# A change to a kernel

A Trainium2 kernel in raw Bass. Each change is traced through the code before it is run; then its result is given, and at the end why.

## The inputs

From the reference program:

~~~python
D_MODEL = 2048
BATCH = 1
SEQ = 256
DEPTH = 4
N_MIXERS = 3
ROPE_THETA = 10000.0
EPS = 1e-6
NEG = -1e30
DA_QK_DIM = 128
DA_V_DIM = 2 * DA_QK_DIM
DA_HEADS = D_MODEL // DA_V_DIM
DA_WIDTH = DA_HEADS * DA_V_DIM
DA_QBLOCK = 128
DA_IN = 2 * DA_HEADS * DA_QK_DIM * 2 + DA_WIDTH + DA_WIDTH
SW_HEAD_DIM = 64
SW_Q_HEADS = D_MODEL // SW_HEAD_DIM
SW_KV_HEADS = SW_Q_HEADS // 8
SW_GROUP = SW_Q_HEADS // SW_KV_HEADS
SW_WIDTH = SW_Q_HEADS * SW_HEAD_DIM
WINDOW = 128
SW_IN = SW_WIDTH + 2 * SW_KV_HEADS * SW_HEAD_DIM + SW_WIDTH
ML_HEADS = 8
ML_V_DIM = D_MODEL // ML_HEADS
ML_QK_DIM = ML_V_DIM // 2
ML_WIDTH = ML_HEADS * ML_V_DIM
ML_CHUNK = 64
ML_IN = 2 * ML_HEADS * ML_QK_DIM + ML_WIDTH + ML_WIDTH + 2 * ML_HEADS + ML_WIDTH
N_A = (DEPTH + 2) // 3
N_B = (DEPTH + 1) // 3
N_C = DEPTH // 3
kernel_name = "hybrid_diffattn_swa_sink_mlstm_gated"
_drawn_inputs = setup_inputs
def setup_inputs(seed: int = 0) -> dict:
    key = jax.random.key(seed)
    ks = jax.random.split(key, 16)
    f32 = jnp.float32
    nrm = lambda k, shape, s: jax.random.normal(k, shape, f32) * s
    x = jax.random.normal(ks[0], (BATCH, SEQ, D_MODEL), f32)
    positions = jnp.broadcast_to(jnp.arange(SEQ, dtype=jnp.int32), (BATCH, SEQ))
    norm_g = 1.0 + nrm(ks[1], (DEPTH, D_MODEL), 0.02)
    final_g = 1.0 + nrm(ks[2], (D_MODEL,), 0.02)
    da_w_in = nrm(ks[3], (N_A, D_MODEL, DA_IN), D_MODEL ** -0.5)
    da_w_out = nrm(ks[4], (N_A, DA_WIDTH, D_MODEL), DA_WIDTH ** -0.5)
    da_lambda = nrm(ks[5], (N_A, 4, DA_QK_DIM), 0.1)
    da_subln_g = 1.0 + nrm(ks[6], (N_A, DA_V_DIM), 0.02)
    sw_w_in = nrm(ks[7], (N_B, D_MODEL, SW_IN), D_MODEL ** -0.5)
    sw_w_out = nrm(ks[8], (N_B, SW_WIDTH, D_MODEL), SW_WIDTH ** -0.5)
    sw_sinks = nrm(ks[9], (N_B, SW_Q_HEADS), 0.5)
    ml_w_in = nrm(ks[10], (N_C, D_MODEL, ML_IN), D_MODEL ** -0.5)
    ib = nrm(ks[11], (N_C, ML_HEADS), 0.1)
    fb = 3.0 + nrm(ks[12], (N_C, ML_HEADS), 0.5)
    ml_b_gates = jnp.concatenate([ib, fb], axis=-1)
    ml_w_out = nrm(ks[13], (N_C, ML_WIDTH, D_MODEL), ML_WIDTH ** -0.5)
    ml_norm_g = 1.0 + nrm(ks[14], (N_C, ML_V_DIM), 0.02)
    return {"x": x, "positions": positions, "norm_g": norm_g, "final_g": final_g,
            "da_w_in": da_w_in, "da_w_out": da_w_out, "da_lambda": da_lambda, "da_subln_g": da_subln_g,
            "sw_w_in": sw_w_in, "sw_w_out": sw_w_out, "sw_sinks": sw_sinks,
            "ml_w_in": ml_w_in, "ml_b_gates": ml_b_gates, "ml_w_out": ml_w_out, "ml_norm_g": ml_norm_g}
def setup_inputs(seed=0):
    import zlib
    import numpy as np
    out = dict(_drawn_inputs(seed))
    spreads = {}
    factors = {'final_g': 2.766, 'da_subln_g': 4.482, 'sw_sinks': 5.723, 'ml_norm_g': 8.0}
    for name, (base, spread) in spreads.items():
        noise = np.random.default_rng([zlib.crc32(name.encode()), seed]).standard_normal(out[name].shape)
        drawn = base * np.exp(spread * noise) if base else spread * noise
        out[name] = __import__('jax').numpy.asarray(drawn.astype(out[name].dtype))
    for name, factor in factors.items():
        out[name] = (out[name] * factor).astype(out[name].dtype)
    return out
~~~

## The kernel

This version passes the check below. Parts that the changes do not touch are left out, as marked.

~~~python
import math
from contextlib import ExitStack
import numpy as np
import concourse.bass as bass
from concourse import mybir
P = 128
F32 = mybir.dt.float32
F32R = mybir.dt.float32r
I32 = mybir.dt.int32
ALU = mybir.AluOpType
ACT = mybir.ActivationFunctionType
AX_X = mybir.AxisListType.X
D = 2048
S = 256
T = S // P
KC = D // P
JW = 512
PAIRS = KC // 2
RING = 8
LAG = 4
ITERS = 4
# ... lines 22 to 25 left out
LAYERS = [("da", 0), ("sw", 0), ("ml", 0), ("da", 1)]
NL = len(LAYERS)
HEAD_JOBS = {"da": 0, "sw": 1, "ml": 0}
ITER_JOBS = {"da": 4, "sw": 2, "ml": 4}
ITER_EMPTIED_BY = {"da": ["act", "act", "dve", "dve"], "sw": ["act", "dve"], "ml": ["act", "dve", "act", "dve"]}
OUT_JOBS = D // JW
BLK = 3 * P
OUT_ORDER = ([(0, p) for p in range(6)] + [(1, p) for p in range(6)] + [(0, 6), (0, 7), (1, 6), (1, 7)]
             + [(n, p) for n in (2, 3) for p in range(PAIRS)])
X_SUM, X_TURN, X_TOTAL, X_END = (18, 20, 27, 35), 33, 37, (14, 16, 24, 32)
X_WRITE, X_READ = (22, 24, 31, 39), (24, 26, 33, 41)
# ... lines 37 to 55 stand in the diff
    "x_sq":      ((0, 0, 8), (0, 0, 8), (0, 0, 8), (0, 0, 8)),
    "roped":     ((0, 0, 0), (0, 4, 0), (2, 2, 0), (0, 0, 0)),
    "k_hi":      ((0, 0, 0), (0, 0, 0), (4, 0, 0), (0, 0, 0)),
    "sink_set":  ((0, 0, 0), (0, 0, 0), (0, 1, 0), (0, 0, 0)),
    "v_staged":  ((0, 0, 0), (0, 0, 0), (0, 1, 0), (0, 0, 0)),
# ... lines 61 to 67 stand in the diff
    "g_scaled":  ((0, 0, 0), (0, 0, 0), (0, 2, 0), (0, 0, 0)),
    "x_turned":  ((0, 0, 0), (0, 0, 4), (0, 0, 3), (0, 0, 4)),
# ... lines 70 to 91 left out
KINDS = ("start", "da", "sw", "ml")
# ... lines 93 to 96 left out
        at, n = {}, 0
        for l, kind in enumerate(kinds):
# ... lines 99 to 108 left out
def in_iter(l, name, i, n):
    head, per, _ = _counts(l, name)
    return i * per + (BASE[name][l] + head + n)
def in_out(l, name, n):
    head, per, _ = _counts(l, name)
    return BASE[name][l] + head + per * ITERS + n
def _jobs():
    first, loop, out, by = [], [], [], []
    for kind, _ in LAYERS:
# ... lines 118 to 124 left out
JOB0, LOOP0, OUT0, EMPTIED_BY = _jobs()
# ... lines 126 to 139 left out
    def wait(self, but=0):
        self.eng.wait_ge(self.sem, self.more + self.n - but)
    def enter(self, i, per):
        self.at, self.per = self.n, per
# ... lines 144 to 152 left out
class Place:
    def __init__(self, l, phase, i, idx):
        self.l, self.kind, self.phase, self.i, self.idx = l, LAYERS[l][0], phase, i, idx
        self.period = PAIRS * ITER_JOBS[self.kind]
        self.first = isinstance(i, int)
        self.start = l == 0 and phase == "iter" and self.first
    def due(self, when):
        if self.phase == "iter" and when == self.idx:
            return self.i
        if self.phase == "iter" and when == self.idx + self.period and not self.first:
            return self.i - 1
        if self.phase == "out" and when == self.idx + self.period:
            return ITERS - 1
        return None
    def x_due(self, places):
        if self.phase == "out":
            return (self.l, places.index(self.idx)) if self.idx in places else None
        if self.phase == "iter" and not self.first or self.l == 0:
            return None
        at = PAIRS * OUT_JOBS + self.idx + (PAIRS * HEAD_JOBS[self.kind] if self.phase == "iter" else 0)
        return (self.l - 1, places.index(at)) if at in places else None
# ... lines 174 to 176 left out
    kind = LAYERS[l][0]
# ... lines 178 to 194 left out
def build(nc, x, positions, norm_g, final_g, da_w_in, da_w_out, da_lambda, da_subln_g, sw_w_in, sw_w_out,
          sw_sinks, ml_w_in, ml_b_gates, ml_w_out, ml_norm_g, freqs, out):
    ctx = ExitStack()
    with ctx:
        def sb(name, shape, dt=F32):
            return ctx.enter_context(nc.sbuf_tensor(name, shape, dt))
        def sem(name):
            return ctx.enter_context(nc.semaphore(name))
# ... lines 203 to 209 left out
        qs, gs = (sb(n, [P, T, JW]) for n in ("qs", "gs"))
        shared = sb("shared", [P, D])
        ks = shared[:, 0:T * JW].rearrange("p (t n) -> p t n", t=T)
# ... lines 213 to 217 left out
        th = sb("th", [P, T, JW])
# ... lines 219 to 230 left out
        rows = sb("rows", [P, P])
# ... lines 232 to 257 left out
        with ExitStack() as place:
            q0, k0 = (place.enter_context(nc.sbuf_tensor(n, [P, 4, P], F32)) for n in ("q0", "k0"))
            q1_hi, q1_lo = (place.enter_context(nc.sbuf_tensor(n, [P, 4, P], F32R)) for n in ("q1_hi", "q1_lo"))
            kT_hi, kT_lo = (place.enter_context(nc.sbuf_tensor(n, [P, 4, S], F32R)) for n in ("kT_hi", "kT_lo"))
# ... lines 262 to 265 left out
        picks, m_split = sb("picks", [P, 8, P], F32R), sb("m_split", [P, S], F32R)
        fold = sb("fold", [32, 16])
        k_groups = k_all[:].rearrange("p (c a) t x n -> p a c t x n", a=2)
        def k_part(half, a, x):
# ... lines 270 to 277 stand in the diff
                            for own, other in ((p_hi, v_hi), (p_lo, v_lo)))
        v_both = v_hi[:, 2 * BLK:2 * BLK + 2 * P].rearrange("p (t n) -> p t n", t=T)
        th_rows = th[:].rearrange("p t (c n) -> p (t c) n", c=2)
        def q_part(hi, b, a):
            at = 64 * (a if hi else 1 - a)
            return q_split[at:at + 64].rearrange("p (b c a) n -> p b a c n", b=2, a=2)[:, b, a]
        def turned(b):
            return tp[b][:].rearrange("p (c n) -> p c n", c=2)
        def q_turned(b, a):
            return tp[b][64 * a:64 * a + 64, :].rearrange("p (c n) -> p c n", c=2)
        vs_row, gs_row = scr_flat[0:8], gs[0:8].rearrange("p t n -> p (t n)")
        o_blocks = scr_flat[:, 4 * BLK:4 * BLK + T * JW].rearrange("p (t j n) -> p t j n", t=T, j=4)
        o_dram = nc.dram_tensor("o_turning", (P, T * JW), F32, kind="Internal").ap()
# ... lines 291 to 296 stand in the diff
                    gs[:].rearrange("p t (j n) -> p t j n", j=4)]
        x_landed = [th, qs]
        def x_chunk(n, c):
# ... lines 300 to 305 stand in the diff
        RUN = T * (PAD + P)
# ... lines 307 to 309 left out
        def bank(name):
            return ctx.enter_context(nc.psum_tensor(name, [P, 512], F32))
        acc = [[bank(f"acc{b}{t}") for t in range(T)] for b in range(2)]
        tp = [bank(f"tp{b}") for b in range(2)]
        sc = [bank(f"sc{b}") for b in range(2)]
# ... lines 315 to 322 left out
        full = {n: sem(n + "_full") for n in ("tp_0", "tp_1", "sc_0", "sc_1")}
        free = {n: sem(n + "_free") for n in ("tp_0", "tp_1", "sc_0", "sc_1")}
        sig = {n: sem(n) for n in COUNTS if n not in full}
# ... lines 326 to 337 left out
        def wait_emptied(eng, l, j, i=0):
            who, value = emptied(l, j, i)
            eng.wait_ge(act_emptied if who == "act" else dve_emptied, value)
# ... lines 341 to 348 left out
        def _(sp):
# ... lines 350 to 366 left out
            def load_x0(c):
                cols = slice(S * c, S * c + S)
                sp.dma_start(xres[:, :, cols], x[0, :, cols].rearrange("(t p) n -> p t n", p=P)).then_inc(x0_in[c], 16)
            load_x0(0)
            def load_small():
                def small(dst, src):
                    sp.dma_start(dst, src).then_inc(small_in, 16)
# ... lines 374 to 376 left out
                small(scr_flat[:, 0:1024],
# ... lines 378 to 408 stand in the diff
                    s = q % PAIRS
# ... lines 410 to 417 stand in the diff
            def load(w, col, J, pair_of=0, also=None):
                for p in range(PAIRS):
                    s = p
                    sp.wait_ge(pairs_done, PAIRS * J + p + 1 - PAIRS)
                    rows_of = w[P * 2 * p:P * 2 * p + 2 * P, :].rearrange("(k p) n -> p k n", p=P)
                    if pair_of:
                        half = JW // 2
                        for a, arrived in enumerate((raw_half, raw_full)):
                            sp.dma_start(raw[:, 2 * s:2 * s + 2, half * a:half * a + half],
                                         rows_of[:, :, bass.ds(col + pair_of * a, half)]).then_inc(arrived[s], 16)
                    else:
                        sp.dma_start(raw[:, 2 * s:2 * s + 2, :], rows_of[:, :, bass.ds(col, JW)])\
                          .then_inc(raw_full[s], 16)
                    if also:
                        also(p)
            for l, (kind, n) in enumerate(LAYERS):
                w_in = {"da": da_w_in, "sw": sw_w_in, "ml": ml_w_in}[kind][n]
                w_out = {"da": da_w_out, "sw": sw_w_out, "ml": ml_w_out}[kind][n]
# ... lines 436 to 464 stand in the diff
                load_out(w_out, l)
            for t in range(T):
                rows_t = slice(P * t, P * t + P)
                sp.wait_ge(y_ready, 3 * t + 1)
                sp.dma_start(out[0, rows_t, 0:JW], xres[:, t, 0:JW]).then_inc(stored, 16)
                sp.wait_ge(y_act, 2 * t + 1)
                sp.dma_start(out[0, rows_t, JW:2 * JW], xres[:, t, JW:2 * JW]).then_inc(stored, 16)
                sp.wait_ge(y_ready, 3 * t + 3)
                sp.dma_start(out[0, rows_t, 3 * JW:], qs[:, t, :]).then_inc(stored, 16)
            sp.wait_ge(stored, 16 * 4 * T)
# ... lines 475 to 531 left out
        def _(act):
# ... lines 533 to 602 left out
            def v_evac(l, J, i, b, dst, heads=None):
                act.wait_ge(pairs_done, PAIRS * (J + 1))
                act.wait_ge(rstd_ready, 2 * l + 2)
                for t in range(T):
                    src = acc[b][t][:]
                    if heads:
                        src = src.rearrange("p (h n) -> p h n", h=heads)
# ... lines 610 to 617 left out
            def take(dst, name, b_ap, index):
                act.wait_ge(full[name], index + 1)
                act.activation(dst, b_ap, ACT.Copy).then_inc(free[name], 1)
            def exps(l, i, m, slot):
                scale = (128 if LAYERS[l][0] == "da" else 64) ** -0.5
                act.wait_ge(sig["neg_max"], in_iter(l, "neg_max", i, m + 1))
                for t in range(T):
                    cols = slice(0, P) if t == 0 else slice(P, BLK)
                    act.activation(scr[:, slot, cols], scr[:, slot, cols], ACT.Exp, bias=neg_max_t[:, slot, t:t + 1],
                                   scale=scale, accum_out=exp_sum[:, slot, t:t + 1]).then_inc(sig["exp_done"], 1)
            def squares(l, i, h, scale=None):
# ... lines 629 to 635 stand in the diff
                        act.wait_ge(sig["ssq_done"], value)
                    act.activation(junk_o[:], ml_values(h, t)[:, 0:S] if ml else sc[h][:, S * t:S * t + S], ACT.Square,
                                   scale=1.0 if scale is None else scale(h, t),
                                   accum_out=o_ss[:, h, t:t + 1]).then_inc(sig["ssq_done"], 1)
            def o_turned_hi(l, i):
                act.wait_ge(sig["o_moved"], in_iter(l, "o_moved", i, 16))
                for c in range(4):
                    dst = ot_hi[:, bass.ds(4 * i + c, 1), :].rearrange("p a (j n) -> p (a j) n", n=32)
                    act.activation(dst, o_chunk(c), ACT.Copy, scale=scale_col(l, c % 2)).then_inc(sig["t_hi"], 1)
            def side_da(w, l):
                def job(i, j):
                    return LOOP0[l] + 4 * i + j
                par = LOOP0[l] % 2
# ... lines 649 to 662 stand in the diff
                for m in range(4):
                    if (i := w.due(DA["softmax"] + m)) is not None:
# ... lines 665 to 671 stand in the diff
                        squares(l, i, h)
                if (i := w.due(DA["g_tanh"])) is not None:
# ... lines 674 to 676 left out
            def side_sw(w, l):
# ... lines 678 to 680 left out
                if (i := w.due(SW["v_stage"])) is not None:
                    wait_emptied(act, l, JOB0[l])
# ... lines 683 to 728 left out
            def side_ml(w, l):
# ... lines 730 to 732 left out
                if w.phase == "iter" and w.first:
                    if w.idx in (6, 7):
                        if w.idx == 7:
                            act.wait_ge(picks_ready, 1)
                        part = slice(0, P) if w.idx == 6 else slice(32, 40)
# ... lines 738 to 745 left out
                    if w.idx == 17:
                        act.wait_ge(full["tp_1"], in_head(l, "tp_1", 3))
                        act.activation(exp_nm[:], tp[1][:, 0:16].rearrange("p (t h) -> p t h", t=T), ACT.Exp, scale=-1.0)\
                           .then_inc(free["tp_1"], 1)
                    for n in range(4):
                        if w.idx == 17 + min(n, 2):
                            name = f"sc_{n % 2}"
                            take(wide[:, 2 * n:2 * n + 2, :], name, sc[n % 2][:], in_head(l, name, n // 2))
# ... lines 754 to 763 stand in the diff
                        act.activation(scr[:, h, :], scr[:, h, :], ACT.Exp, scale=-1.0).then_inc(sig["exp_done"], 1)
                for h in range(2):
                    if (i := w.due(ML["weigh"][h])) is not None:
                        act.wait_ge(sig["p_whole"], in_iter(l, "p_whole", i, h + 1))
                        act.activation(p_hi[:, h, :], scr[:, 2 + h, :], ACT.Copy).then_inc(sig["p_hi"], 1)
# ... lines 769 to 784 left out
            def pair(w, j0, i, j, p):
                J = j0 + ITER_JOBS[w.kind] * i
# ... lines 787 to 823 left out
        def _(pe):
            def fill_wait(name, index):
                if not isinstance(index, int) or index > 0:
                    pe.wait_ge(free[name], index)
# ... lines 828 to 839 left out
            def turn_eight(src, index):
                for b in range(2):
                    turn_four(src, index[b], b)
# ... lines 843 to 863 left out
            def mixed(h, index):
                name = f"sc_{h}"
                fill_wait(name, index)
                va, vb = ((da_v_hi[:, t, S * h:S * h + S], da_v_lo[:, t, S * h:S * h + S]) for t in range(T))
# ... lines 868 to 883 stand in the diff
                        three(s[:, P:BLK], q1_hi[:, m, :], q1_lo[:, m, :], kT_hi[:, m, :], kT_lo[:, m, :], True, True)\
                            .then_inc(full[name], 1)
# ... lines 886 to 896 stand in the diff
                if w.phase == "iter" and w.first and w.idx == SW["k_T"]:
                    pe.wait_ge(sig["roped"], in_head(l, "roped", 2))
                    fill_wait("sc_1", in_head(l, "sc_1", 0))
# ... lines 900 to 903 left out
                if (i := w.due(SW["q_T"])) is not None:
                    pe.wait_ge(sig["roped"], in_iter(l, "roped", i, 2))
                    turn_eight(lambda t: qs[:, t, :], [in_iter(l, f"tp_{b}", i, 0) for b in range(2)])
                for g in range(4):
                    if (i := w.due(SW["pv"][g])) is not None:
# ... lines 909 to 913 left out
                        hi, lo = sw_p_hi[g % 2], sw_p_lo[g % 2]
# ... lines 915 to 949 left out
            def gates(w, l):
# ... lines 951 to 975 left out
                for n in range(4):
                    if w.idx == 13 + n // 2 * 2:
# ... lines 978 to 981 left out
                        fill_wait(f"sc_{b}", in_head(l, f"sc_{b}", n // 2))
                        for c in range(2):
                            m = pe.matmul(sc[b][:, S * c:S * c + S], picks[:, 2 * n + c, :], m_split[:], start=True, stop=True)
                        m.then_inc(full[f"sc_{b}"], 1)
# ... lines 986 to 1008 stand in the diff
                        first.then_inc(full[f"sc_{h}"], 1)
                        last.then_inc(full[f"tp_{h}"], 1)
            sides = {"da": side_da, "sw": side_sw, "ml": side_ml}
            def inputs_ready(w, j, p):
                if w.start and j == 0:
                    pe.wait_ge(free[f"tp_{p % 2}"], in_out(-1, f"tp_{p % 2}", p // 2 + 1))
                    return
                for b in {0: (0, 1), 6: (0,), 7: (1,)}.get(p, ()):
                    name = f"tp_{b}"
                    if w.phase == "out" and j == 0 and w.kind == "sw":
                        pe.wait_ge(sig["ot_done"], in_iter(w.l, "ot_done", ITERS - 2 if p == 0 else ITERS - 1,
# ... lines 1020 to 1028 left out
            def pair(w, j0, i, j, p):
                J = j0 + ITER_JOBS[w.kind] * i
# ... lines 1031 to 1093 left out
        def _(dve):
# ... lines 1095 to 1177 left out
            def x_turned_lo(l, n):
                if l == NL - 1:
                    return
                if not x_on_pe(l, n):
                    dve.wait_ge(sig[f"x_moved_{n % 2}"], in_out(l, f"x_moved_{n % 2}", 16 * (n // 2 + 1)))
                    for c in range(4):
                        at = KC * (l + 1) + 4 * n + c
                        lo, hi = (buf[:, 4 * n + c, :].rearrange("p (j n) -> p j n", n=32)
# ... lines 1186 to 1189 left out
                    op.then_inc(sig["x_lo"], 1)
# ... lines 1191 to 1193 left out
            def x_half_turned_lo(l, n, b):
                at = KC * (l + 1) + 4 * n + 2 * b
                turned_lo(lambda c: xt_lo[:, 4 * n + c, :], lambda c: xt_hi[:, 4 * n + c, :].bitcast(F32), b, f"tp_{b}",
                          x_tp(l, n)[b], [gcol[:, at + c2:at + c2 + 1] for c2 in range(2)],
                          in_out(l, "t_hi", 4 * n + 2 * b))
            def o_turn(l, i, uses):
# ... lines 1200 to 1211 stand in the diff
                    lo, hi = (buf[:, bass.ds(4 * i + c, 1), :].rearrange("p a (j n) -> p (a j) n", n=32)
# ... lines 1213 to 1218 left out
            def sum_squares(l):
                dve.wait_ge(sig["x_sq"], in_out(l, "x_sq", 8))
# ... lines 1221 to 1294 left out
            def v_rest(l, i, b, hi, lo, heads=None):
                for t in range(T):
                    dve.wait_ge(sig["v_hi"], in_iter(l, "v_hi", i, t + 1))
                    src = acc[b][t][:]
                    if heads:
                        src = src.rearrange("p (h n) -> p h n", h=heads)
                    dve.scalar_tensor_tensor(lo[:, t], src, rstd[:, t:t + 1], hi[:, t].bitcast(F32), ALU.mult, ALU.subtract)\
                       .then_inc(dve_emptied, 1)
            def side_da(w, l):
                n_da = LAYERS[l][1]
                par = LOOP0[l] % 2
                for t in range(T):
                    if (i := w.due(DA["q_evac"] + t)) is not None:
                        wait_emptied(dve, l, LOOP0[l], i)
                        rope(qs, t, 4, 64, cos_a, sin_a, JW, in_iter(l, "roped", i, t))
# ... lines 1310 to 1325 stand in the diff
                for h in range(2):
                    if (i := w.due(DA["diff"][h])) is not None:
# ... lines 1328 to 1331 left out
                        blocks = (slice(0, P), slice(P, BLK))
# ... lines 1333 to 1340 left out
                if (i := w.due(DA["v_evac"])) is not None:
# ... lines 1342 to 1348 stand in the diff
                if (i := w.due(DA["gate"])) is not None:
                    gate(l, LOOP0[l] + 4 * i + 3, i, 1 - par)
# ... lines 1351 to 1460 left out
            def gates(w, l):
# ... lines 1462 to 1467 left out
                    dve.tensor_copy(gate_rows, tp[0][0:32, 0:S]).then_inc(free["tp_0"], 1)
# ... lines 1469 to 1490 left out
                    dve.tensor_copy(F_t[:].rearrange("p a b -> p (a b)"), tp[1][:, 0:24]).then_inc(free["tp_1"], 1)
# ... lines 1492 to 1499 left out
                    dve.tensor_copy(F_r[:], r[:, 1]).then_inc(free["tp_0"], 1)
                    dve.wait_ge(free["tp_0"], in_head(l, "tp_0", 2))
                    own.wait()
                for n in range(7):
                    if w.idx == 14 + n // 4:
                        step = 2 ** n
                        src, dst = (run_a, run_b) if n % 2 == 0 else (run_b, run_a)
# ... lines 1507 to 1512 left out
                if w.idx == 15:
                    src, dst = run_b, run_a
# ... lines 1515 to 1518 left out
                    hi, lo = (m_split[at:at + 8].rearrange("p (t n) -> p t n", t=T) for at in (0, 32))
                    dve.tensor_tensor(m_r[:], top, F_r[:], ALU.add).then_inc(gate_dve, 1)
                    chain(dve.tensor_copy(hi, top))
                    dve.tensor_tensor(lo, top, hi.bitcast(F32), ALU.subtract).then_inc(gate_dve, 1)
            to_view = scr_flat[:, 4 * BLK:4 * BLK + T * JW].rearrange("p (t n) -> p t n", t=T)
            def side_ml(w, l):
# ... lines 1525 to 1538 stand in the diff
                            dve.wait_ge(free[f"sc_{h}"], in_head(l, f"sc_{h}", 1))
                            dve.wait_ge(gate_dve, 4)
# ... lines 1541 to 1543 left out
                        head = 2 * i + h
# ... lines 1545 to 1565 left out
                if (i := w.due(ML["v_evac"])) is not None:
                    v_rest(l, i, 1 - par, ml_v_hi[:, :, :, 0:S], ml_v_lo[:, :, :, 0:S], heads=2)
# ... lines 1568 to 1574 stand in the diff
                    chain(dve.scalar_tensor_tensor(den_i[:], den_s[:], -1.0, den_s[:], ALU.mult, ALU.max))
# ... lines 1576 to 1582 left out
                if (i := w.due(ML["gate"])) is not None:
                    wait_emptied(dve, l, LOOP0[l] + 2, i)
# ... lines 1585 to 1689 left out
~~~

## The check

Each version is built for the chip and then run in the instruction-level simulator with its race detector on. The run must end, and the outputs must be finite and agree with the reference within bounds. A version can fail by a data race, a semaphore race, a deadlock, NaN or inf, wrong values, a read of memory that it has not written, or a refusal by the build. The simulator fills memory that was never written with NaN and refuses most reads of bytes that still belong to an earlier tile. The race detector takes semaphore waits and drains, with what follows from them, as order. Queue order serves between TensorE's matmuls and transposes, except in the row-tile case below; on another engine it does not order a compute instruction's write after an earlier compute instruction's read, whatever the distance. It also counts as data races, when nothing orders them, two engines on one PSUM bank and 32-partition quadrant, reads included; two matmuls from different row tiles of one tiling mode into one bank and quadrant; and two Pool instructions in which different Q7 cores both read or both write the same 16 partitions, the cores being counted from each operand's start partition. A wait on an engine's compute instruction covers its earlier compute instructions. Most reads of SBUF or PSUM bytes last written under another tensor's name are refused, padding included.

## Change 1, to the kernel above

~~~diff
--- before.py
+++ after.py
@@ -37,19 +37,19 @@
 X_SPLIT, X_SPLIT_PE = (24, 26, 33, 40), 37
 X_GAIN = (20, 22, 29)
 MOVED = {"da": 4, "sw": 3, "ml": 4}
-DA = dict(q_evac=11, q_T=10, q_copy=14, k_evac=19, k_T=18, k_copy=22, v_evac=27,
+DA = dict(q_evac=11, q_turn=12, q_write=19, q_read=21, q_copy=20, k_evac=19, k_T=18, k_copy=22, v_evac=27,
           score=20, softmax=24, diff=(26, 28), p_T=(24, 26), p_copy=(28, 30), pv=(27, 29), ssq=(31, 33),
-          g_tanh=35, gate=36, mix=37, o_write=42, o_read=44, o_split=43)
+          g_tanh=35, gate=36, mix=37, o_write=43, o_read=45, o_split=45)
 SW = dict(kv_evac=3, sink_set=10, v_stage=14, k_T=5, k_hi=9, k_lo=(10, 13), q_evac=11, q_T=11, q_hi=(15, 16), q_lo=(15, 15, 17, 18),
           score=12, softmax=16, p_T=14, p_copy=18, pv=(17, 19, 21, 23), o_sum=(22, 24, 26, 28),
           sink=(20, 24), den=(22, 25), g_tanh=19, gate=20, g_scale=(23, 26), g_T=(22, 24),
           o_gate=(26, 28), o_hi=(27, 29), o_lo=(29, 30))
-ML = dict(qk_evac=11, qk_T=15, qk_copy=19, score=(17, 18), decay=(18, 19), weigh=(21, 22),
+ML = dict(qk_evac=11, q_turn=12, q_write=17, q_read=19, qk_copy=19, score=(17, 18), decay=(18, 19), weigh=(21, 22),
           v_evac=19, pv=(20, 21), den=25, ssq=26, comb=29, o_tanh=27,
-          g_tanh=35, gate=36, mix=37, o_write=42, o_read=44, o_split=43)
+          g_tanh=35, gate=36, mix=37, o_write=43, o_read=45, o_split=45)
 COUNTS = {
-    "tp_0":      ((0, 0, 4), (0, 3, 0), (0, 6, 1), (2, 2, 0)),
-    "tp_1":      ((0, 0, 4), (0, 3, 0), (0, 6, 1), (3, 2, 0)),
+    "tp_0":      ((0, 0, 4), (0, 2, 0), (0, 6, 1), (2, 1, 0)),
+    "tp_1":      ((0, 0, 4), (0, 2, 0), (0, 6, 1), (3, 1, 0)),
     "sc_0":      ((0, 0, 0), (0, 3, 0), (0, 8, 0), (2, 2, 0)),
     "sc_1":      ((2, 0, 0), (0, 3, 0), (1, 4, 0), (2, 2, 0)),
     "t_hi":      ((0, 0, 16), (0, 4, 16), (0, 2, 16), (0, 4, 16)),
@@ -61,7 +61,11 @@
     "split_hi":  ((0, 0, 0), (0, 0, 0), (0, 4, 0), (0, 0, 0)),
     "split_lo":  ((0, 0, 0), (0, 0, 0), (0, 2, 0), (0, 0, 0)),
     "neg_max":   ((0, 0, 0), (0, 4, 0), (0, 8, 0), (0, 0, 0)),
-    "qk_hi":     ((0, 0, 0), (0, 4, 0), (0, 0, 0), (0, 2, 0)),
+    "qk_hi":     ((0, 0, 0), (0, 3, 0), (0, 0, 0), (0, 2, 0)),
+    "q_turned":  ((0, 0, 0), (0, 1, 0), (0, 0, 0), (0, 1, 0)),
+    "q_written": ((0, 0, 0), (0, 64, 0), (0, 0, 0), (0, 64, 0)),
+    "q_moved":   ((0, 0, 0), (0, 16, 0), (0, 0, 0), (0, 16, 0)),
+    "q_lo":      ((0, 0, 0), (0, 1, 0), (0, 0, 0), (0, 2, 0)),
     "v_hi":      ((0, 0, 0), (0, 2, 0), (0, 1, 0), (0, 2, 0)),
     "p_hi":      ((0, 0, 0), (0, 2, 0), (0, 8, 0), (0, 2, 0)),
     "o_rest":    ((0, 0, 0), (0, 0, 0), (0, 4, 0), (0, 0, 0)),
@@ -270,8 +274,7 @@
             return k_groups[64 * half:64 * half + 64, a, :, :, x, :]
         def k_turned(a):
             return sc[1][64 * a:64 * a + 64, :].rearrange("p (c t n) -> p c t n", c=2, t=T)
-        ml_q1, ml_k1 = q0, k0
-        ml_q_hi, ml_q_lo, ml_k0_hi, ml_k0_lo = kT_hi, kT_lo, q1_hi, q1_lo
+        ml_q_hi, ml_q_lo, ml_k0_hi, ml_k0_lo = kT_hi, kT_lo, q1_hi[:, 2:4, :], q1_lo[:, 2:4, :]
         da_v_hi, da_v_lo = (a[:, 0:T * JW].rearrange("p (t n) -> p t n", t=T) for a in (v_hi, v_lo))
         ml_v_hi, ml_v_lo = (a[:].rearrange("p (t h n) -> p t h n", t=T, h=2) for a in (v_hi, v_lo))
         sw_p_hi, sw_p_lo = ([own, other[:, 0:2 * BLK].rearrange("p (h n) -> p h n", h=2)]
@@ -291,6 +294,16 @@
         o_rows = o_dram.rearrange("(j n) (t i r) -> n t j i r", j=4, t=T, i=4)
         def o_chunk(c):
             return th[:].rearrange("p t (j k n) -> p (t j) k n", j=4, k=4)[:, :, c, :]
+        q_dram = nc.dram_tensor("q_turning", (P, T * JW), F32, kind="Internal").ap()
+        q_rows = q_dram.rearrange("(j n) (t i r) -> n t j i r", j=4, t=T, i=4)
+        q_landed = qs[:].rearrange("p t (i k r) -> p (t i) k r", i=4, k=4)
+        ml_k1 = gs[:, 1, 0:S].rearrange("p (k n) -> p k n", k=2)
+        def q_chunks(c, t=None, n=None):
+            blocks = slice(0, 8) if t is None else slice(4 * t, 4 * t + 4)
+            part = q_landed[:, blocks]
+            return part[:, :, c, :] if n is None else part[:, :, c:c + n, :].rearrange("p a k r -> p k a r")
+        def in_blocks(part):
+            return part.rearrange("p k (a r) -> p k a r", r=32)
         x_dram = [nc.dram_tensor(f"x_turning{b}", (P, T * JW), F32, kind="Internal").ap() for b in range(2)]
         x_rows = [d.rearrange("(j n) (t i r) -> n t j i r", j=4, t=T, i=4) for d in x_dram]
         x_blocks = [scr_flat[:, 4 * BLK:4 * BLK + T * JW].rearrange("p (t j n) -> p t j n", t=T, j=4),
@@ -300,6 +313,8 @@
             return x_landed[n % 2][:].rearrange("p t (j k n) -> p (t j) k n", j=4, k=4)[:, :, c, :]
         def x_on_pe(l, n):
             return l < 0 or l < NL - 1 and n >= MOVED[LAYERS[l][0]]
+        def x_kept(l, n):
+            return l == NL - 1 or x_on_pe(l, n)
         def x_tp(l, n):
             use = n if l < 0 else n - MOVED[LAYERS[l][0]]
             return [in_out(l, f"tp_{b}", use) for b in range(2)]
@@ -378,31 +393,42 @@
                       da_lambda.rearrange("l a n -> (l a n)").rearrange("(a n) -> a n", a=1).to_broadcast([P, 1024]))
                 small(sinks[:], sw_sinks.to_broadcast([P, 32]))
                 small(gbias[:], ml_b_gates.to_broadcast([P, 16]))
-            def move_o(l, i, idx):
-                at = idx + PAIRS * ITER_JOBS[LAYERS[l][0]]
-                if LAYERS[l][0] == "sw":
-                    return
-                if at == DA["o_write"]:
-                    sp.wait_ge(sig["o_turned"], in_iter(l, "o_turned", i, 1))
-                    for b in range(4):
-                        sp.dma_start(o_rows[:, :, :, b, :], o_blocks[32 * b:32 * b + 32]).then_inc(sig["o_written"], 16)
-                if at == DA["o_read"]:
-                    sp.wait_ge(sig["o_written"], in_iter(l, "o_written", i, 64))
-                    sp.dma_start(th[:].rearrange("p t n -> p (t n)"), o_dram).then_inc(sig["o_moved"], 16)
-            def move_x(l, at):
-                for n in range(MOVED[LAYERS[l][0]] if 0 <= l < NL - 1 else 0):
+            def write(rows, blocks, turned, value, written):
+                sp.wait_ge(sig[turned], value)
+                for i in range(4):
+                    sp.dma_start(rows[:, :, :, i, :], blocks[32 * i:32 * i + 32]).then_inc(sig[written], 16)
+            def read(landing, rows, written, value, moved):
+                sp.wait_ge(sig[written], value)
+                sp.dma_start(landing[:].rearrange("p t n -> p (t n)"), rows).then_inc(sig[moved], 16)
+            def move_q(w, l):
+                when = DA if w.kind == "da" else ML
+                if (i := w.due(when["q_write"])) is not None:
+                    write(q_rows, o_blocks, "q_turned", in_iter(l, "q_turned", i, 1), "q_written")
+                if (i := w.due(when["q_read"])) is not None:
+                    read(qs, q_dram, "q_written", in_iter(l, "q_written", i, 64), "q_moved")
+            def move_o(w, l):
+                when = DA if w.kind == "da" else ML
+                if (i := w.due(when["o_write"])) is not None:
+                    write(o_rows, o_blocks, "o_turned", in_iter(l, "o_turned", i, 1), "o_written")
+                if (i := w.due(when["o_read"])) is not None:
+                    read(th, o_dram, "o_written", in_iter(l, "o_written", i, 64), "o_moved")
+            def move_x(w):
+                if (ln := w.x_due(X_WRITE)) is not None and not x_kept(*ln):
+                    l, n = ln
+                    b = n % 2
+                    write(x_rows[b], x_blocks[b], "x_turned", in_out(l, "x_turned", n + 1), f"x_written_{b}")
+                if (ln := w.x_due(X_READ)) is not None and not x_kept(*ln):
+                    l, n = ln
                     b, use = n % 2, n // 2
-                    if at == X_WRITE[n]:
-                        sp.wait_ge(sig["x_turned"], in_out(l, "x_turned", n + 1))
-                        for i in range(4):
-                            sp.dma_start(x_rows[b][:, :, :, i, :], x_blocks[b][32 * i:32 * i + 32])\
-                              .then_inc(sig[f"x_written_{b}"], 16)
-                    if at == X_READ[n]:
-                        sp.wait_ge(sig[f"x_written_{b}"], in_out(l, f"x_written_{b}", 64 * (use + 1)))
-                        if use:
-                            sp.wait_ge(sig["x_lo"], in_out(l, "x_lo", n - 1))
-                        sp.dma_start(x_landed[b][:].rearrange("p t n -> p (t n)"), x_dram[b])\
-                          .then_inc(sig[f"x_moved_{b}"], 16)
+                    if use:
+                        sp.wait_ge(sig["x_lo"], in_out(l, "x_lo", n - 1))
+                    read(x_landed[b], x_dram[b], f"x_written_{b}", in_out(l, f"x_written_{b}", 64 * (use + 1)),
+                         f"x_moved_{b}")
+            def moves(w):
+                if w.kind != "sw":
+                    move_o(w, w.l)
+                    move_q(w, w.l)
+                move_x(w)
             def load_out(w, l):
                 for q in range(len(OUT_ORDER)):
                     n, p = OUT_ORDER[q]
@@ -410,8 +436,7 @@
                     sp.wait_ge(pairs_done, PAIRS * (OUT0[l] - 1) + q + 1)
                     rows_of = w[P * 2 * p:P * 2 * p + 2 * P, :].rearrange("(k p) n -> p k n", p=P)
                     sp.dma_start(raw[:, 2 * s:2 * s + 2, :], rows_of[:, :, JW * n:JW * n + JW]).then_inc(raw_full[s], 16)
-                    move_o(l, ITERS - 1, q)
-                    move_x(l, q)
+                    moves(Place(l, "out", None, q))
                     if l == NL - 1 and q == 2 * PAIRS:
                         sp.dma_start(shared[:],
                                      final_g.rearrange("(a n) -> a n", a=1).to_broadcast([P, D])).then_inc(final_in, 16)
@@ -436,29 +461,23 @@
                 def iteration(i):
                     J = LOOP0[l] + ITER_JOBS[kind] * i
                     opening = l == 0 and isinstance(i, int)
-                    ahead = PAIRS * (OUT_JOBS + HEAD_JOBS[kind])
-                    def moves(p):
-                        if isinstance(i, int):
-                            move_x(l - 1, ahead + PAIRS + p)
-                        else:
-                            move_o(l, i - 1, PAIRS + p)
-                    moves_0 = (lambda p: move_x(l - 1, ahead + p)) if isinstance(i, int) else None
+                    also = [lambda p, j=j: moves(Place(l, "iter", i, PAIRS * j + p)) for j in range(ITER_JOBS[kind])]
                     if kind == "da":
                         for j in range(4):
                             if opening and j == 0:
                                 load_first(w_in)
                             else:
-                                load(w_in, D * j + JW * i, J + j, also={0: moves_0, 1: moves}.get(j))
+                                load(w_in, D * j + JW * i, J + j, also=also[j])
                     elif kind == "sw":
-                        load(w_in, JW * i, J, also=moves_0)
-                        load(w_in, D + JW + JW * i, J + 1)
+                        load(w_in, JW * i, J, also=also[0])
+                        load(w_in, D + JW + JW * i, J + 1, also=also[1])
                     else:
-                        load(w_in, JW // 2 * i, J, pair_of=D // 2, also=moves_0)
-                        load(w_in, D + JW * i, J + 1, also=moves)
-                        load(w_in, 2 * D + JW * i, J + 2)
-                        load(w_in, 3 * D + 16 + JW * i, J + 3)
+                        load(w_in, JW // 2 * i, J, pair_of=D // 2, also=also[0])
+                        load(w_in, D + JW * i, J + 1, also=also[1])
+                        load(w_in, 2 * D + JW * i, J + 2, also=also[2])
+                        load(w_in, 3 * D + 16 + JW * i, J + 3, also=also[3])
                 if kind == "sw":
-                    load(w_in, D, JOB0[l], also=lambda p: move_x(l - 1, PAIRS * OUT_JOBS + p))
+                    load(w_in, D, JOB0[l], also=lambda p: moves(Place(l, "head", None, p)))
                 iteration(0)
                 with sp.Fori(1, ITERS) as i:
                     iteration(i)
@@ -629,7 +648,7 @@
                 ml = LAYERS[l][0] == "ml"
                 act.wait_ge(full[f"sc_{h}"], in_iter(l, f"sc_{h}", i, 2 if ml else 3))
                 if ml:
-                    act.wait_ge(full[f"tp_{h}"], in_iter(l, f"tp_{h}", i, 2))
+                    act.wait_ge(full[f"tp_{h}"], in_iter(l, f"tp_{h}", i, 1))
                 for t in range(T):
                     value = in_iter(l, "ssq_done", i, 2 * h + t)
                     if not (l == 0 and isinstance(i, int) and i == 0 and h + t == 0):
@@ -649,14 +668,13 @@
                 if (i := w.due(DA["q_evac"])) is not None:
                     evac(l, job(i, 0), i, par, qs)
                 if (i := w.due(DA["q_copy"])) is not None:
-                    for b in range(2):
-                        act.wait_ge(full[f"tp_{b}"], in_iter(l, f"tp_{b}", i, 1))
-                        act.activation(q1_hi[:, 2 * b:2 * b + 2, :], turned(b)[:, :, P:S], ACT.Copy).then_inc(sig["qk_hi"], 1)
+                    act.wait_ge(sig["q_moved"], in_iter(l, "q_moved", i, 16))
+                    act.activation(in_blocks(q1_hi[:]), q_chunks(0, 1, 4), ACT.Copy).then_inc(sig["qk_hi"], 1)
                 if (i := w.due(DA["k_evac"])) is not None:
                     evac(l, job(i, 1), i, 1 - par, ks)
                 if (i := w.due(DA["k_copy"])) is not None:
                     for b in range(2):
-                        act.wait_ge(full[f"tp_{b}"], in_iter(l, f"tp_{b}", i, 2))
+                        act.wait_ge(full[f"tp_{b}"], in_iter(l, f"tp_{b}", i, 1))
                         act.activation(kT_hi[:, 2 * b:2 * b + 2, :], turned(b), ACT.Copy).then_inc(sig["qk_hi"], 1)
                 if (i := w.due(DA["v_evac"])) is not None:
                     v_evac(l, job(i, 2), i, par, da_v_hi)
@@ -665,7 +683,7 @@
                         exps(l, i, m, m)
                 for h in range(2):
                     if (i := w.due(DA["p_copy"][h])) is not None:
-                        act.wait_ge(full[f"tp_{h}"], in_iter(l, f"tp_{h}", i, 3))
+                        act.wait_ge(full[f"tp_{h}"], in_iter(l, f"tp_{h}", i, 2))
                         act.activation(p_hi[:, h, :], tp[h][:, 0:BLK], ACT.Copy).then_inc(sig["p_hi"], 1)
                 for h in range(2):
                     if (i := w.due(DA["ssq"][h])) is not None:
@@ -754,10 +772,9 @@
                 if (i := w.due(ML["qk_evac"])) is not None:
                     evac(l, job(i, 0), i, par, qs)
                 if (i := w.due(ML["qk_copy"])) is not None:
-                    act.wait_ge(full["tp_0"], in_iter(l, "tp_0", i, 1))
-                    act.activation(ml_q_hi[:, 0:2, :], turned(0), ACT.Copy).then_inc(sig["qk_hi"], 1)
-                    act.wait_ge(full["tp_1"], in_iter(l, "tp_1", i, 1))
-                    act.activation(ml_k0_hi[:, 0:2, :], turned(1)[:, :, 0:P], ACT.Copy).then_inc(sig["qk_hi"], 1)
+                    act.wait_ge(sig["q_moved"], in_iter(l, "q_moved", i, 16))
+                    act.activation(in_blocks(ml_q_hi[:, 0:2, :]), q_chunks(0, None, 2), ACT.Copy).then_inc(sig["qk_hi"], 1)
+                    act.activation(in_blocks(ml_k0_hi[:, 0:2, :]), q_chunks(2, 0, 2), ACT.Copy).then_inc(sig["qk_hi"], 1)
                 for h in range(2):
                     if (i := w.due(ML["decay"][h])) is not None:
                         act.wait_ge(sig["decay_arg"], in_iter(l, "decay_arg", i, h + 1))
@@ -868,16 +885,14 @@
                 _, last = weighted(sc[h][:, 0:S], sc[h][:, S:2 * S], h, va, vb)
                 last.then_inc(full[name], 1)
             def side_da(w, l):
-                if (i := w.due(DA["q_T"])) is not None:
-                    pe.wait_ge(sig["roped"], in_iter(l, "roped", i, 2))
-                    turn_eight(lambda t: qs[:, t, :], [in_iter(l, f"tp_{b}", i, 0) for b in range(2)])
                 if (i := w.due(DA["k_T"])) is not None:
                     pe.wait_ge(sig["roped"], in_iter(l, "roped", i, 4))
-                    turn_eight(lambda t: ks[:, t, :], [in_iter(l, f"tp_{b}", i, 1) for b in range(2)])
+                    turn_eight(lambda t: ks[:, t, :], [in_iter(l, f"tp_{b}", i, 0) for b in range(2)])
                 for m in range(4):
                     if (i := w.due(DA["score"] + m)) is not None:
+                        pe.wait_ge(sig["q_lo"], in_iter(l, "q_lo", i, 1))
                         for b in range(2):
-                            pe.wait_ge(free[f"tp_{b}"], in_iter(l, f"tp_{b}", i, 2))
+                            pe.wait_ge(free[f"tp_{b}"], in_iter(l, f"tp_{b}", i, 1))
                         name, s = f"sc_{m % 2}", sc[m % 2]
                         fill_wait(name, in_iter(l, name, i, m // 2))
                         pe.matmul(s[:, 0:P], q0[:, m, :], k0[:, m, :], start=True, stop=True)
@@ -886,11 +901,11 @@
                 for h in range(2):
                     if (i := w.due(DA["p_T"][h])) is not None:
                         pe.wait_ge(sig["diff_done"], in_iter(l, "diff_done", i, 2 * h + 2))
-                        fill_wait(f"tp_{h}", in_iter(l, f"tp_{h}", i, 2))
+                        fill_wait(f"tp_{h}", in_iter(l, f"tp_{h}", i, 1))
                         for c in range(3):
                             turn(tp[h][:, P * c:P * c + P], scr[:, 2 * h, P * c:P * c + P], f"tp_{h}" if c == 2 else None)
                     if (i := w.due(DA["pv"][h])) is not None:
-                        pe.wait_ge(free[f"tp_{h}"], in_iter(l, f"tp_{h}", i, 3))
+                        pe.wait_ge(free[f"tp_{h}"], in_iter(l, f"tp_{h}", i, 2))
                         wait_emptied(pe, l, LOOP0[l] + 2, i)
                         mixed(h, in_iter(l, f"sc_{h}", i, 2))
             def side_sw(w, l):
@@ -986,23 +1001,19 @@
             def side_ml(w, l):
                 if w.phase == "iter" and w.first:
                     gates(w, l)
-                if (i := w.due(ML["qk_T"])) is not None:
-                    wait_emptied(pe, l, LOOP0[l], i)
-                    turn_eight(lambda t: qs[:, t, :], [in_iter(l, f"tp_{b}", i, 0) for b in range(2)])
                 for h in range(2):
                     if (i := w.due(ML["score"][h])) is not None:
-                        for b in range(2):
-                            pe.wait_ge(free[f"tp_{b}"], in_iter(l, f"tp_{b}", i, 1))
+                        pe.wait_ge(sig["q_lo"], in_iter(l, "q_lo", i, 2))
                         fill_wait(f"sc_{h}", in_iter(l, f"sc_{h}", i, 0))
                         three(sc[h][:, 0:S], ml_k0_hi[:, h, :], ml_k0_lo[:, h, :], ml_q_hi[:, h, :], ml_q_lo[:, h, :], True, True)
-                        pe.matmul(sc[h][:, S:BLK], ml_k1[:, h, :], ml_q1[:, h, :], start=True, stop=True)\
+                        pe.matmul(sc[h][:, S:BLK], ml_k1[:, h, :], q_chunks(h, 1), start=True, stop=True)\
                           .then_inc(full[f"sc_{h}"], 1)
                     if (i := w.due(ML["pv"][h])) is not None:
                         wait_emptied(pe, l, LOOP0[l] + 1, i)
                         pe.wait_ge(free[f"sc_{h}"], in_iter(l, f"sc_{h}", i, 1))
                         pe.wait_ge(gate_dve, 7)
                         fill_wait(f"sc_{h}", in_iter(l, f"sc_{h}", i, 1))
-                        fill_wait(f"tp_{h}", in_iter(l, f"tp_{h}", i, 1))
+                        fill_wait(f"tp_{h}", in_iter(l, f"tp_{h}", i, 0))
                         pe.wait_ge(sig["p_lo"], in_iter(l, "p_lo", i, h + 1))
                         va, vb = ((ml_v_hi[:, t, h, :], ml_v_lo[:, t, h, :]) for t in range(T))
                         first, last = weighted(ml_values(h, 0), ml_values(h, 1), h, va, vb)
@@ -1200,12 +1211,17 @@
                 for h in range(2):
                     dve.wait_ge(free[f"sc_{h}"], in_iter(l, f"sc_{h}", i, uses))
                     if LAYERS[l][0] == "ml":
-                        dve.wait_ge(free[f"tp_{h}"], in_iter(l, f"tp_{h}", i, 2))
+                        dve.wait_ge(free[f"tp_{h}"], in_iter(l, f"tp_{h}", i, 1))
                 if not (isinstance(i, int) and i == 0):
                     dve.wait_ge(sig["o_moved"], in_iter(l, "o_moved", i, 0))
                 op = dve.transpose(o_blocks.rearrange("p t j (k n) -> p t k j n", n=32),
                                    gs[:].rearrange("p t (k j n) -> p t k j n", k=4, j=4))
                 op.then_inc(sig["o_turned"], 1)
+            def q_turn(l, i):
+                if not (isinstance(i, int) and i == 0):
+                    dve.wait_ge(sig["o_written"], in_iter(l, "o_written", i, 0))
+                dve.transpose(o_blocks.rearrange("p t j (k n) -> p t k j n", n=32),
+                              qs[:].rearrange("p t (k j n) -> p t k j n", k=4, j=4)).then_inc(sig["q_turned"], 1)
             def o_turned_lo(l, i):
                 dve.wait_ge(sig["o_moved"], in_iter(l, "o_moved", i, 16))
                 for c in range(4):
@@ -1310,16 +1326,23 @@
                     if (i := w.due(DA["k_evac"] + t)) is not None:
                         wait_emptied(dve, l, LOOP0[l] + 1, i)
                         rope(ks, t, 4, 64, cos_a, sin_a, JW, in_iter(l, "roped", i, 2 + t))
-                for n, (at, whole, hi, lo, cols) in enumerate((("q_copy", q0, q1_hi, q1_lo, slice(P, S)),
-                                                               ("k_copy", k0, kT_hi, kT_lo, slice(0, S)))):
-                    if (i := w.due(DA[at])) is not None:
-                        for b in range(2):
-                            two = slice(2 * b, 2 * b + 2)
-                            dve.wait_ge(full[f"tp_{b}"], in_iter(l, f"tp_{b}", i, n + 1))
-                            dve.wait_ge(sig["qk_hi"], in_iter(l, "qk_hi", i, 2 * n + b + 1))
-                            dve.tensor_copy(whole[:, two, :], turned(b)[:, :, 0:P])
-                            dve.tensor_tensor(lo[:, two, :], turned(b)[:, :, cols], hi[:, two, :].bitcast(F32), ALU.subtract)\
-                               .then_inc(free[f"tp_{b}"], 1)
+                if (i := w.due(DA["q_turn"])) is not None:
+                    dve.wait_ge(sig["roped"], in_iter(l, "roped", i, 2))
+                    q_turn(l, i)
+                if (i := w.due(DA["q_copy"])) is not None:
+                    dve.wait_ge(sig["q_moved"], in_iter(l, "q_moved", i, 16))
+                    dve.tensor_copy(in_blocks(q0[:]), q_chunks(0, 0, 4))
+                    dve.wait_ge(sig["qk_hi"], in_iter(l, "qk_hi", i, 1))
+                    dve.tensor_tensor(in_blocks(q1_lo[:]), q_chunks(0, 1, 4), in_blocks(q1_hi[:].bitcast(F32)), ALU.subtract)\
+                       .then_inc(sig["q_lo"], 1)
+                if (i := w.due(DA["k_copy"])) is not None:
+                    for b in range(2):
+                        two = slice(2 * b, 2 * b + 2)
+                        dve.wait_ge(full[f"tp_{b}"], in_iter(l, f"tp_{b}", i, 1))
+                        dve.wait_ge(sig["qk_hi"], in_iter(l, "qk_hi", i, b + 2))
+                        dve.tensor_copy(k0[:, two, :], turned(b)[:, :, 0:P])
+                        dve.tensor_tensor(kT_lo[:, two, :], turned(b), kT_hi[:, two, :].bitcast(F32), ALU.subtract)\
+                           .then_inc(free[f"tp_{b}"], 1)
                 for m in range(4):
                     if (i := w.due(DA["softmax"] + m)) is not None:
                         row_maxima(l, i, m, m, m % 2, in_iter(l, f"sc_{m % 2}", i, m // 2), mask_da)
@@ -1342,7 +1365,7 @@
                     v_rest(l, i, par, da_v_hi, da_v_lo)
                 for h in range(2):
                     if (i := w.due(DA["p_copy"][h])) is not None:
-                        dve.wait_ge(full[f"tp_{h}"], in_iter(l, f"tp_{h}", i, 3))
+                        dve.wait_ge(full[f"tp_{h}"], in_iter(l, f"tp_{h}", i, 2))
                         dve.wait_ge(sig["p_hi"], in_iter(l, "p_hi", i, h + 1))
                         dve.tensor_tensor(p_lo[:, h, :], tp[h][:, 0:BLK], p_hi[:, h, :].bitcast(F32), ALU.subtract)\
                            .then_inc(free[f"tp_{h}"], 1)
@@ -1525,14 +1548,17 @@
                 par = LOOP0[l] % 2
                 if w.phase == "iter" and w.first:
                     gates(w, l)
+                if (i := w.due(ML["q_turn"])) is not None:
+                    wait_emptied(dve, l, LOOP0[l], i)
+                    q_turn(l, i)
                 if (i := w.due(ML["qk_copy"])) is not None:
-                    for b, (whole, hi, lo, cols) in enumerate(((ml_q1, ml_q_hi, ml_q_lo, slice(0, S)),
-                                                               (ml_k1, ml_k0_hi, ml_k0_lo, slice(0, P)))):
-                        dve.wait_ge(full[f"tp_{b}"], in_iter(l, f"tp_{b}", i, 1))
+                    dve.wait_ge(sig["q_moved"], in_iter(l, "q_moved", i, 16))
+                    dve.tensor_copy(in_blocks(ml_k1[:, 0:2, :]), q_chunks(2, 1, 2))
+                    for b, (hi, lo, src) in enumerate(((ml_q_hi, ml_q_lo, q_chunks(0, None, 2)),
+                                                       (ml_k0_hi, ml_k0_lo, q_chunks(2, 0, 2)))):
                         dve.wait_ge(sig["qk_hi"], in_iter(l, "qk_hi", i, b + 1))
-                        dve.tensor_copy(whole[:, 0:2, :], turned(b)[:, :, P:S])
-                        dve.tensor_tensor(lo[:, 0:2, :], turned(b)[:, :, cols], hi[:, 0:2, :].bitcast(F32), ALU.subtract)\
-                           .then_inc(free[f"tp_{b}"], 1)
+                        dve.tensor_tensor(in_blocks(lo[:, 0:2, :]), src, in_blocks(hi[:, 0:2, :].bitcast(F32)), ALU.subtract)\
+                           .then_inc(sig["q_lo"], 1)
                 for h in range(2):
                     if (i := w.due(ML["decay"][h])) is not None:
                         if w.first:
@@ -1568,7 +1594,7 @@
                 if (i := w.due(ML["den"])) is not None:
                     for h in range(2):
                         dve.wait_ge(full[f"sc_{h}"], in_iter(l, f"sc_{h}", i, 2))
-                        dve.wait_ge(full[f"tp_{h}"], in_iter(l, f"tp_{h}", i, 2))
+                        dve.wait_ge(full[f"tp_{h}"], in_iter(l, f"tp_{h}", i, 1))
                         for t in range(T):
                             own.step(dve.tensor_copy(den_s[:, h, t:t + 1], ml_values(h, t)[:, S:S + 1]))
                     own.wait()
~~~

### Trace

1. The diff, hunk by hunk.
- Schedules: `q_turn`, `q_write`, `q_read` are added; DA `q_copy` goes 14 to 20; `o_write`, `o_read`, `o_split` go to 43, 45, 45.
- `COUNTS`: iteration fills of tp_0/tp_1 go 3 to 2 (da) and 2 to 1 (ml); da `qk_hi` goes 4 to 3; `q_turned`, `q_written`, `q_moved`, `q_lo` are new.
- Views: `ml_k0_*` move to `q1_*[:, 2:4]`; `ml_k1` moves into `gs[:, 1, 0:S]`; `q_dram`, `q_landed` (over `qs`), `q_chunks` and `in_blocks` are new.
- sp: `write`, `read`, `move_q`, `move_o`, `move_x`, `moves` replace two functions; every load gets an `also`.
- ACT, PE, DVE: q (da) and q plus k (ml) come from `qs` after a DRAM trip instead of PE transposes; tp indices are lowered.

2. Counts. DA tp_b now has k_T at index 0 and p_T at index 1. The copies wait full 1 and 2, `pv` waits free 2. `qk_hi` gets one increment from q and two from k; DVE waits 1, then `b + 2` = 2, 3. ML tp_h has only the `pv` fill: `fill_wait(..., 0)`, full 1 in `squares` and `den`, free 1 in `o_turn`. `q_lo` is 1 in da and 2 in ml. `q_written` is 4 DMAs × 16 = 64 and `q_moved` is 16. All agree with the table.

3. Do the values land in the right places? `dve.transpose` has the same in/out views for `qs` as `o_turn` has for `gs`, and `q_rows` equals `o_rows` in form. A column of `qs` is 128k + 32j + n. After the trip, DRAM row (j n) holds t, i, k, r, so partition is the feature within chunk k and the token is 128t + 32i + r. `q_landed` is `p (t i) k r`; for t=1 the blocks are 4 to 7. `in_blocks` writes position 32a + r. For ml, `q_chunks(0, None, 2)` is 8 blocks × 32 = 256 tokens of q, and `q_chunks(2, 0, 2)` is k, in columns 256 to 511 by the `pair_of` load. Each operand of these copies has three free dimensions at most (k, a, r), and t merges with i because 4 × 128 = 512. The values and shapes hold.

4. sp placement. `Place.due` gives i at `when == idx`, and i-1 at `idx + period`. With period 32, o_write 43 falls on idx 11 of the next iteration, o_read on 13; q_write/q_read 19/21 (da) and 17/19 (ml) stay in their own iteration. In the out phase only o is due, since no q place is 32 or more. Iteration 0 gets no o. `load_first` has no `also`, but idx 0 to 7 at l=0 carries no move. `x_due` computes 32 + idx in a da/ml iteration 0, the same in the sw head, and 40 + idx in the sw iteration, so write 39 is sw head idx 7 and read 41 is sw idx 1. No move is lost.

5. At out idx 24, `move_x` now issues write n=1 before read n=0, the reverse of the old loop. Could sp wait for `x_turned` 2 while DVE waits for `x_moved_0`? The n=0 split is at `X_SPLIT[0]` = 24, and the n=1 place is `X_SUM` 20, ahead of it. The exact turning line is left out; the printed places put it earlier, so no cycle shows.

6. Cycle among sp, PE, DVE for q. A load at idx s waits for PE pair s-8 (`PAIRS * J + p + 1 - PAIRS`). PE trails DVE by `LAG` = 4; `k_copy=22` serving `score=20` confirms this. In da, q_turn is at DVE 12 after both rope halves. sp write at 19 has its loads out and waits q_turned; read at 21 needs pair 13. DVE and ACT stop at 20 for `q_moved`, with pairs up to about 19 split, so PE can finish 13. PE score 20 waits q_lo from DVE 20. In ml, read at 19 needs pair 11, while DVE and ACT stop at 19; PE score 17 matches DVE 21. PE gates at 13 and 15 depend on DVE places up to 15 and on ACT's takes at 17 and 18, all before the stop at 19. No loop closes.

7. `o_blocks` now serves q and o. q_turn of iteration i≥1 at DVE 12 waits `in_iter(l, "o_written", i, 0)`, all DMAs of iteration i-1, issued at sp 11. It does not wait on its own earlier q DMAs directly, but DVE waited `q_moved`, and sp issued that read only after `q_written`. The same chain covers `o_turn` at 37. For i=0, the region may hold `x_blocks[0]`; its last use n=2 is split at 33, and `x_turned_lo` waits `x_moved_0`, before idx 12 of the next layer.

8. Among the writers near scr columns 1536 and up, da scores use slots 0 to 3, which end at 4 × 384 = 1536. ML `to_view` is that very region; `o_tanh` is at 27, after ACT's own `q_moved` wait at 19. `vs_row` is rows 0 to 8 of `scr_flat` during the gates; which columns the runs take is in left-out lines, and `RUN` is a short width, so no overlap is shown.

9. `qs` landing. The read DMA overwrites `qs` after `q_written`, which follows `q_turned`, thus after the transpose read. ML PE reads `q_chunks(h, 1)` behind `q_lo` 2, which follows DVE's `q_moved` wait. The next ACT evac of `qs` at idx 11 follows `squares`, which waited full sc 2, later on PE than the score matmuls. In da, ACT waited `neg_max`, produced after DVE's q_lo. `q_dram` is rewritten only after q_turned of i+1, itself after q_moved of i.

10. `ml_k1` in `gs`. DVE writes it at 19; is the earlier `o_turn` read of `gs` at idx 5 ordered, since DVE queue order does not serve? The `o_written` wait in q_turn follows sp's wait on `o_turned`, which closes it. `gate` at 36 rewrites `gs` after DVE waited full sc 2, past PE's score read. In iteration 0 `gs_row` holds scan rows; `ml_k1` is flat columns 512 to 767, and at idx 15 a `chain` wait follows the `m_r` write. `ml_k0_*` halves are written by ACT and DVE under their own name before PE reads them.

11. `th` landing moves from idx 12 to idx 13 with splits at 13; `g_tanh` writes th at idx 3 of that period and next at 35, and x read n=0 is at 24. DMA to semaphores follows the Trainium skill's "DMA: Bandwidth & Descriptors": the full count means landed, which 64 and 16 respect.

12. Forecast. No printed line gives a failure. The riskiest new access is the reuse of `o_blocks` by `q_turn` while o's DMAs may still read it; the `o_written` wait closes it. What remains uncertain are the left-out gate buffers in iteration 0 of ml. A pass is the forecast.

Verdict before the run: it passes the check (chance of passing: 77 in 100).

### Result

The version passed the check. It also gave the right result on a Trainium2 chip.

## Why change 1 passed

A near version failed with a data race:

~~~text
RaceCondition: Single-core race (core 0)
WRITE(k0) without proper synchronization with prior op READ(picks) which is PE instruction #3976, but this WRITE is only synchronized with PE instructions through #3963.
Prior Instruction I-7643 :  PE Matmult wait:S[sc_0_free]>=45 out=[dt.float32@sc0_set:[[512, 128], [1, 256]]] in=[dt.float32r@m_split_set:[[256, 128], [1, 256]], dt.float32r@picks_set+512:[[1024, 128], [1, 128]]] start_tensor_calc=True stop_tensor_calc=True tile_size=(128, 128) tile_position=(0, 0) 
Current Instruction I-12244 : DVE TensorCopy wait:S[q_moved]>=80 out=[dt.float32@k0_set:[[512, 128], [1, 256]]] in=[dt.float32@qs_set+576:[[1024, 128], [32, 2], [128, 4], [1, 32]]] 
~~~

From that version to this one:

~~~diff
--- before.py
+++ after.py
@@ -275,5 +275,5 @@
         def k_turned(a):
             return sc[1][64 * a:64 * a + 64, :].rearrange("p (c t n) -> p c t n", c=2, t=T)
-        ml_q_hi, ml_q_lo, ml_k0_hi, ml_k0_lo = kT_hi, kT_lo, q1_hi, q1_lo
+        ml_q_hi, ml_q_lo, ml_k0_hi, ml_k0_lo = kT_hi, kT_lo, q1_hi[:, 2:4, :], q1_lo[:, 2:4, :]
         da_v_hi, da_v_lo = (a[:, 0:T * JW].rearrange("p (t n) -> p t n", t=T) for a in (v_hi, v_lo))
         ml_v_hi, ml_v_lo = (a[:].rearrange("p (t h n) -> p t h n", t=T, h=2) for a in (v_hi, v_lo))
@@ -298,5 +298,5 @@
         q_rows = q_dram.rearrange("(j n) (t i r) -> n t j i r", j=4, t=T, i=4)
         q_landed = qs[:].rearrange("p t (i k r) -> p (t i) k r", i=4, k=4)
-        ml_k1 = k0
+        ml_k1 = gs[:, 1, 0:S].rearrange("p (k n) -> p k n", k=2)
         def q_chunks(c, t=None, n=None):
             blocks = slice(0, 8) if t is None else slice(4 * t, 4 * t + 4)
~~~

The easiest place to break was memory shared under two names. `k0` and `q1_hi` are allocated in `with ExitStack() as place`, and `picks` and `m_split` after it. The message shows that `picks` and `k0` overlap. Element 512 is byte 2048, which fits `k0` lying behind the 2048 bytes of `q0`.

In ml, PE reads `picks` and `m_split` in the gate matmuls at 13 and 15. Before change 1, DVE's copy into `k0` waited on `full["tp_1"]`, raised by the PE transposes of `qk_T=15`, which follow those matmuls. The change removes that wait. `q_moved` is fed by DVE's turn and DMAs, so it does not cover the `picks` read, which is #3976: the copy is synchronized with PE only through #3963.

The near version kept `ml_k1 = k0` and raced there. The passing line `ml_k1 = gs[:, 1, 0:S]...` moves the write away from `picks`. The ml q operand is read straight from `qs`, so `q0` is not written in ml either.

The slice `q1_hi[:, 2:4, :]` likely avoids `m_split` (1024 bytes, two 512-byte blocks) in the same way. The message does not name that pair, and no run shows hunk 1 alone.

The deciding rule, from the message and the check: a DVE write needs semaphore order after the PE read of the same bytes.

The trace in hindsight. But the deciding fact is missing: step 10 checks the order on `gs` soundly, yet it never asks why `ml_k1` left `k0`, nor that `picks` overlaps `k0` and that removing `full["tp_b"]` removed the order after PE's gate matmuls. Step 2 recounts the fills correctly without listing that lost wait. Steps 5, 8 and 10 rested partly on left-out lines: the place of the x turn, the width `RUN` (`PAD` is not printed), and the scan rows in `gs_row`. The pass settles for the simulator the doubts of steps 5 and 8 and the gate buffers named in step 12. The correct chip result agrees.

To carry over. When a change replaces PE transposes by DMA moves, list what the removed `full` waits also ordered, and check each destination that shares bytes with another tensor PE reads earlier, such as `k0` with `picks`.
